# A change to a kernel

A Trainium2 kernel in raw Bass. Each change is traced through the code before it is run; then its result is given, and at the end why.

## The inputs

From the reference program:

~~~python
D_MODEL = 1024
BATCH = 1
SEQ = 512
DEPTH = 1
EPS = 1e-6
HG_HEADS = 8
HG_DK = 128
HG_DV = D_MODEL // HG_HEADS
HG_KW = HG_HEADS * HG_DK
HG_VW = HG_HEADS * HG_DV
HG_CHUNK = 32
CONV_WIDTH = D_MODEL
CONV_K = 31
IN_SIZES = (HG_KW, HG_KW, HG_VW, HG_VW, CONV_WIDTH, CONV_WIDTH, D_MODEL, D_MODEL)
IN_SPLITS = tuple(int(s) for s in np.cumsum(IN_SIZES)[:-1])
N_IN = sum(IN_SIZES)
PEER_HEADS = 8
PEER_NKEYS = 128
PEER_EXPERTS = PEER_NKEYS * PEER_NKEYS
PEER_DQ = 256
PEER_TOPK = 16
PEER_BLOCK = 128
DEPTH_2 = 2
N_MIXERS = 3
HEAD_DIM = 64
BLOCK = 128
D_FF = 4 * D_MODEL
A_HEADS = D_MODEL // HEAD_DIM
A_GROUPS = ((128, 1, 6), (512, 4, 5), (2048, 16, 5))
B_HEADS = D_MODEL // (2 * HEAD_DIM)
C_HEADS = D_MODEL // HEAD_DIM
C_KV_HEADS = 4
C_GROUP = C_HEADS // C_KV_HEADS
GRID_W = 64
ROPE_THETA = 10000.0
AXIS_ROPE_DIM = HEAD_DIM // 2
NUM_BUCKETS = 32
REL_MAX_DISTANCE = 1024
REL_BIAS_HEADS = A_HEADS
_drawn_inputs = setup_inputs
def setup_inputs(seed=0):
    out = dict(first_inputs(seed))
    for name, value in second_inputs(seed + 1).items():
        if name != "x":
            out[name + "_2"] = value
    return out
def setup_inputs(seed=0):
    import zlib
    import numpy as np
    out = dict(_drawn_inputs(seed))
    spreads = {}
    factors = {'ada_b': 2.876,
     'norm1_g': 6.731,
     'hg_norm_g': 8.0,
     'conv_b': 7.927,
     'conv_ln_g': 8.0,
     'conv_ln_b': 8.0,
     'norm2_g': 6.133,
     'norm_mix_g_2': 4.848,
     'norm_final_g_2': 8.237,
     'b_lambda_2': 4.903,
     'b_subln_g_2': 46.441,
     'norm_mlp_g_2': 3.424}
    for name, (base, spread) in spreads.items():
        noise = np.random.default_rng([zlib.crc32(name.encode()), seed]).standard_normal(out[name].shape)
        drawn = base * np.exp(spread * noise) if base else spread * noise
        out[name] = jnp.asarray(drawn.astype(out[name].dtype))
    for name, factor in factors.items():
        out[name] = (out[name] * factor).astype(out[name].dtype)
    return out
~~~

## The kernel

This version passes the check below. Parts that the changes do not touch are left out, as marked.

~~~python
from contextlib import ExitStack, contextmanager
import numpy as np
import concourse.bass as bass
from concourse import mybir
from concourse.alu_op_type import AluOpType as ALU
P = 128
T = 512
D = 1024
KT = D // P
TT = T // P
EPS = 1e-6
HEADS = 8
CONV_K = 31
LEVELS = (64, 32, 16, 8, 4, 2, 1)
PEER_HEADS, NKEYS, TOPK = 8, 128, 16
# ... lines 16 to 19 left out
GROUPS = 16
# ... lines 21 to 26 left out
BANKS = 4
Q_ADA1, Q_HEADS, Q_GATES, Q_WA, Q_WB, Q_WOUT, Q_WQ, Q_PEER = 0, 2, 6, 10, 11, 12, 13, 15
Q_QKV_A, Q_WO_A, Q_MLP_A = 47, 50, 51
Q_QKV_B, Q_WO_B, Q_MLP_B, Q_END = 59, 62, 63, 71
N_SPLIT = 8 * (Q_END - Q_HEADS)
COLS = {}
_n = 0
for _name, _w in (("c", 8), ("ada_b", 48), ("norm1", 8), ("lb0", 8), ("lb1", 8), ("hgn", 8), ("conv_w", 8 * CONV_K),
                  ("conv_b", 8), ("ln_g", 8), ("ln_b", 8), ("norm2", 8), ("final", 8), ("mix0", 8), ("mix1", 8),
                  ("mlp0", 8), ("mlp1", 8), ("final2", 8), ("subln", 1)):
    COLS[_name] = _n
    _n += _w
NCOLS = _n
# ... lines 40 to 45 stand in the diff
    def value(self):
        v = self.count
# ... lines 48 to 50 left out
    def mark(self, ins):
        ins.then_inc(self.sem, 1)
        self.count += 1
    def wait(self):
        self.eng.wait_ge(self.sem, self.value())
    def done(self, ins):
        self.mark(ins)
        self.wait()
# ... lines 59 to 64 left out
    def loop(self, n, per):
        at = self.count
        with self.eng.Fori(0, n) as i:
            self.regs.append((i, per))
            yield i
            self.regs.pop()
        assert self.count - at == per, (self.count - at, per)
        self.count = at + n * per
def build(nc, panels, xT, cols, consts, lmask, keysT, oh, rel, blam, ada_rest, outT, gdram, adram, btab, strips_dram):
# ... lines 74 to 77 left out
    v_, s_, g_, t_ = nc.vector, nc.scalar, nc.gpsimd, nc.tensor
    ctx = ExitStack()
    with ctx:
# ... lines 81 to 87 left out
        def sem(name):
            return ctx.enter_context(nc.semaphore(name))
        ps = ctx.enter_context(nc.psum_tensor("ps", [P, 8, 512], F32))
        hT = sb("hT", [P, KT, T])
        BF16 = mybir.dt.bfloat16
        uT, uT_r = both("uT", [P, KT, T])
        ring, ring_r = both("ring", [P, RING, KT, P])
        high_w = sb("high_w", [P, RING, KT, P], F32R)
        sq, sq_r = both("sq", [P, KT, T])
        st = sb("st", [P, 4, T])
        ms, sr, rt, rstd = (st[:, n, :] for n in range(4))
        cc = sb("cc", [P, NCOLS])
        cst = sb("cst", [P, 2 * P])
        ones = sb("ones", [P, P])
        act_out = sb("act_out", [P, 1, T])
        rbs = sb("rbs", [35, 16])
        ada = sb("ada", [P, 48])
        small = sb("small", [P, 96])
# ... lines 106 to 108 left out
        parts = [sb(f"part{n}", [P, KT, T], F32R) for n in range(4)]
# ... lines 110 to 132 left out
        ulo = part_x
# ... lines 134 to 174 left out
        crep = slotT[:].rearrange("p a b -> p (a b)")[:, 0:256]
        hid = [parts[2 * par:2 * par + 2] for par in range(2)]
# ... lines 177 to 183 stand in the diff
        pt = view(22272, 2, TT, T)
        qs = sq[:, 3:5, :]
        ks = sq[:, 5:7, :]
        vf = view(22272, 2, T)
# ... lines 188 to 201 left out
        bank_free = [sem(f"bank_free{i}") for i in range(BANKS)]
        x_in, c_in, in_ready = sem("x_in"), sem("c_in"), sem("in_ready")
        cols_in, tabs_in, row_sb = sem("cols_in"), sem("tabs_in"), sem("row_sb")
        dve_step, ones_set = sem("dve_step"), sem("ones_set")
        sq_ready, u_ready = sem("sq_ready"), sem("u_ready")
        stat_done, rs_ms, rs_sqrt = sem("stat_done"), sem("rs_ms"), sem("rs_sqrt")
# ... lines 208 to 216 left out
        lvl_done, lvl_evac, v_free = sem("lvl_done"), sem("lvl_evac"), sem("v_free")
        o_copied, osq_ready, og_ready = sem("o_copied"), sem("osq_ready"), sem("og_ready")
# ... lines 219 to 225 stand in the diff
        hot_ready, gmm_done, g_evac, g_out = (sem(n) for n in (
            "hot_ready", "gmm_done", "g_evac", "g_out"))
        a_out = sem("a_out")
        a_in = [sem(f"a_in{i}") for i in range(4)]
        vt_done, vt_sb = sem("vt_done"), sem("vt_sb")
# ... lines 231 to 239 left out
        o_high, zeps_set = sem("o_high"), sem("zeps_set")
        b_high, b_out, b_log = sem("b_high"), sem("b_out"), sem("b_log")
# ... lines 242 to 244 left out
        def col(name, k=0):
            return cc[:, COLS[name] + k:COLS[name] + k + 1]
        @block.sync
        def _(sp):
            for j in range(RING):
                sp.dma_start(ring[:, j], panels[j]).then_inc(w_slot[j], 16)
            with sp.Fori(0, 8 * Q_END // RING - 1) as i:
# ... lines 252 to 258 stand in the diff
        def _(pe):
            not_split = [8 * Q_HEADS]
            def start_panel(q8, j, split, unit=8):
                if unit == 4:
                    pe.wait_ge(lo_ready, q8 * 4 + (j + 1 - not_split[0]))
                    pe.wait_ge(bank_free[j], q8 * 1 + 0)
# ... lines 265 to 269 left out
                if not (isinstance(q8, int) and q8 * 2 + j // BANKS == 0):
                    pe.wait_ge(bank_free[j % BANKS], q8 * 2 + j // BANKS)
            def panel(q8, j, x, n=T, unit=8, ready=None):
                split = isinstance(x, tuple)
                start_panel(q8, j, split, unit)
                out = ps[:, j % BANKS, 0:n]
                for k in range(KT):
                    if ready:
                        pe.wait_ge(ready[0], ready[1] + k + 1)
                    if split:
                        wh, wl = (w[:, j % RING, k, :] for w in (high_w, ring_r))
                        xh, xl = (part[:, k, :] for part in x)
                        t_.matmul(out, wh, xh, start=(k == 0), stop=False)
                        t_.matmul(out, wh, xl, start=False, stop=False)
                        last = t_.matmul(out, wl, xh, start=False, stop=(k == KT - 1))
                    else:
                        last = t_.matmul(out, ring[:, j % RING, k, :], x[:, k, 0:n], start=(k == 0), stop=(k == KT - 1))
                last.then_inc(gemm_done, 1)
# ... lines 288 to 298 left out
            def stat(idx, tiles, ready, at):
                if idx:
                    pe.wait_ge(rs_ms, idx)
                for k, tile in enumerate(tiles):
                    pe.wait_ge(ready, at + k + 1)
# ... lines 304 to 322 stand in the diff
                for half in range(2):
                    last = t_.matmul(ps[0:16, 2 * tab + half, :], rbs[:], ohs[:, tab, half * 512:half * 512 + 512],
# ... lines 325 to 363 left out
            def head_level(h, hh, n):
                bank = 7 if n % 2 == 0 else 5
# ... lines 366 to 463 left out
            for tt in range(TT):
# ... lines 465 to 471 left out
                with pe.Fori(0, 4) as c:
                    for j in range(4):
                        for par in range(2):
# ... lines 475 to 477 left out
                            for k in range(4):
                                last = t_.matmul(ps[:, 6 + par, k * P:(k + 1) * P], brng[:, 4 * par + k, :],
                                                 arng[:, 4 * par + k, :], start=True, stop=True)
                            last.then_inc(gmm_done, 1)
                        panel(c + (2 * Q_PEER + PER_TILE * tt + 3), j, (uT_r, sq_r), unit=4)
            with pe.Fori(0, 2 * GROUPS - PER_TILE * TT) as i:
# ... lines 484 to 492 stand in the diff
                    panel(q, j, tuple(hid[par]))
# ... lines 494 to 500 stand in the diff
                    up(i * 4 + (q8 + 3))
                    down(s, i * 4 + (q8 + 4), 1, i * 2 + 1)
                e = q8 + 2 * groups - 3
                up(e)
                down(s, e + 1, 0, groups - 2)
                down(s, e + 2, 1, groups - 1, 5 if s == 1 else 7)
            q = Q_PEER + GROUPS
            down(0, q, 0, 0)
            with pe.Fori(0, GROUPS // 2 - 1) as i:
# ... lines 510 to 521 stand in the diff
                        pe.wait_ge(vt_sb, 8 * s + j - 1)
                    for tt in range(TT):
                        last = t_.transpose(ps[:, 4 + j % 2, tt * P:(tt + 1) * P], vf[:, j % 2, tt * P:(tt + 1) * P], ident)
                    last.then_inc(vt_done, 1)
# ... lines 526 to 531 left out
                for b in range(BANKS):
                    pe.wait_ge(bank_free[b], 2 * (q_qkv + 3))
# ... lines 534 to 547 left out
                def weighted(n, par, hh, u, kt):
# ... lines 549 to 552 left out
                    ins = t_.matmul(ps[:, 6 + (hh if s == 0 else 0), :], vs[:, par, kt, :], pt[:, hh if s == 0 else par, kt, :],
# ... lines 554 to 601 left out
                else:
# ... lines 603 to 607 left out
                    for kt in range(TT):
# ... lines 609 to 621 stand in the diff
        @block.scalar
        def _(act):
            act.dma_start(cc[:], cols).then_inc(cols_in, 16)
            for dst, src in ((ohs, oh), (rbs[:], rel)):
                act.dma_start(dst, src).then_inc(tabs_in, 16)
            act.dma_start(hT[:], xT).then_inc(x_in, 16)
            for dst, src in ((lam, blam), (cst[:], consts), (lm, lmask)):
                act.dma_start(dst, src).then_inc(c_in, 16)
            def taken(q8, j):
                act.wait_ge(gemm_done, q8 * 8 + (j + 1))
            def high(q8, j):
# ... lines 633 to 635 left out
                s_.activation(high_w[:, j % RING], ring[:, j % RING], ACT.Copy).then_inc(hi_ready, 1)
            def root(idx, n):
                s_.activation(small[:, 94:95], ones[:, 0:1], ACT.Abs_reciprocal_sqrt).then_inc(warm, 1)
# ... lines 639 to 666 stand in the diff
                if r == 0:
                    act.wait_ge(ada_evac, 2)
                for k in range(KT):
                    act.wait_ge(upre, n + k + 1)
                    if r < 2:
                        ins = s_.activation(uT_r[:, k, :], sq[:, k, :], ACT.Identity, bias=ada[:, 24 * r + k:24 * r + k + 1])
                    else:
                        ins = s_.activation(uT_r[:, k, :], sq[:, k, :], ACT.Copy)
                    ins.then_inc(x_high, 1)
            act.wait_ge(cols_in, 16)
            s_.activation(small[:, 0:8], cc[:, COLS["c"]:COLS["c"] + 8], ACT.Silu).then_inc(silu_c, 1)
# ... lines 678 to 680 left out
            for n in range(4):
                s_.activation(gtab[:, n // 2, (n % 2) * 512:(n % 2) * 512 + 512], ps[0:16, n, :], ACT.Copy, scale=-1.0).then_inc(tab_sb, 1)
# ... lines 683 to 687 left out
            for half in range(2):
                s_.activation(ada_row[:, T * half:T * half + T], ps[0:1, 6 + half, :], ACT.Copy).then_inc(row_sb, 1)
# ... lines 690 to 842 left out
            for tt in range(TT):
# ... lines 844 to 851 left out
                with act.Fori(0, 4) as c:
                    for j in range(4):
                        for par in range(2):
                            act.wait_ge(gmm_done, tt * 32 + c * 8 + (2 * j + par + 3))
                            s_.activation(gbuf[:, :, bass.ds(c * 32 + (8 * j + 4 * par), 4)].rearrange("p i t -> p t i"),
                                          ps[:, 6 + par, :].rearrange("p (a b) -> p a b", a=4), ACT.Copy).then_inc(g_evac, 1)
# ... lines 858 to 867 left out
            def fetch(m8, j, first=False):
                if not first:
                    act.wait_ge(hid_ready[0], m8 * 8 + (j - 3))
                act.dma_start(gel[:, j % 4:j % 4 + 1, :], adram[bass.ds(m8 * 8 + j, 1)].rearrange("n p t -> p n t")
                              if not isinstance(m8, int) else adram[8 * m8 + j:8 * m8 + j + 1].rearrange("n p t -> p n t"))\
# ... lines 873 to 878 stand in the diff
                    s_.activation(gel[:, j % 4, :], ps[:, j % BANKS, :], ACT.Relu).then_inc(bank_free[j % BANKS], 1)
                    high(q, j + 3)
            def down(q):
                for j in range(8):
                    taken(q, j)
                    high(q, j + 3)
# ... lines 885 to 913 left out
            act.wait_ge(a_out, 16 * (8 * GROUPS) + 16)
            for j in range(4):
                fetch(1, j)
            q = Q_PEER + GROUPS
            stored_down(q, 0, 0)
            with act.Fori(0, GROUPS // 2 - 2) as i:
                stored_down(i * 2 + (q + 1), i * 2 + 1, 1)
                stored_down(i * 2 + (q + 2), i * 2 + 2, 0)
# ... lines 922 to 947 stand in the diff
                if s == 0:
# ... lines 949 to 956 left out
                def turned(to, u, qt):
                    act.wait_ge(a["tr_done"], u * 4 + (qt + 1))
                    s_.activation(pt[:, to, :, qt * P:(qt + 1) * P],
                                  ps[:, 4 + qt % 2, :].rearrange("p (a b) -> p a b", a=TT), ACT.Copy).then_inc(a["pt_ready"], 1)
# ... lines 961 to 965 left out
                def out_a(n, hh, u):
                    act.wait_ge(a["av_done"], u * 1 + 1)
                    rows = slice(64 * hh, 64 * hh + 64)
                    s_.activation(qT[rows, bass.ds(n, 1), :] if not isinstance(n, int) else qT[rows, n:n + 1, :],
                                  ps[rows, 6 + hh, :], ACT.Copy).then_inc(a["o_ready"], 1)
                def copied_b(u):
                    act.wait_ge(a["av_done"], u + 1)
                    s_.activation(sq[:, 1 + u % 2, :], ps[:, 6, :], ACT.Copy).then_inc(a["o_ready"], 1)
                    act.wait_ge(a["o_ready"], u + 2)
                    act.wait_ge(stat_done, u + RS_B)
                    s_.activation(sq[:, 0, :], sq[:, 1 + u % 2, :], ACT.Square).then_inc(bsq_ready, 1)
                def root_b(u):
                    act.wait_ge(rs_ms, u + (RS_B + 1))
                    s_.activation(sr[:], ms[:], ACT.Ln).then_inc(b_log, 1)
                    act.wait_ge(b_log, u + 1)
# ... lines 981 to 987 stand in the diff
                        if more:
# ... lines 989 to 999 left out
                def stage_qk(n, par):
                    sl = slice(n, n + 1) if isinstance(n, int) else bass.ds(n, 1)
                    s_.activation(qs[:, par:par + 1, :], qT[:, sl, :], ACT.Copy).then_inc(a["staged"], 1)
                    s_.activation(ks[:, par:par + 1, :], kT[:, sl, :], ACT.Copy).then_inc(a["staged"], 1)
                def stage_v(n, par):
                    vsl = slice(n * P, n * P + P) if isinstance(n, int) else bass.ds(n * P, P)
                    s_.activation(vs[:, par], vtok[:, :, vsl], ACT.Copy).then_inc(a["v_staged"], 1)
# ... lines 1007 to 1026 left out
                for b in range(BANKS):
                    act.wait_ge(bank_free[b], 2 * (q_qkv + 3))
                act.wait_ge(vt_sb, 8 * s + 8)
                if s == 0:
# ... lines 1031 to 1045 left out
                    act.wait_ge(a["lse"], 3)
                    s_.activation(zs[:, 1], zs[:, 0], ACT.Exp).then_inc(a["lse"], 1)
# ... lines 1048 to 1054 stand in the diff
                    for n in range(B_HEADS):
                        round_b(n)
                    root_b(6)
                    high_b(6)
                    copied_b(7)
                    root_b(7)
# ... lines 1061 to 1073 stand in the diff
        def _(ve):
            S = Steps(ve, dve_step)
            def taken(q8, j):
                ve.wait_ge(gemm_done, q8 * 8 + (j + 1))
            def evacuated(q8, j):
# ... lines 1079 to 1109 stand in the diff
                    scaled(r, k, gain)
                if r in SPLIT_NORM:
                    low_x(r)
            v_.memset(ones[:], 1.0).then_inc(ones_set, 1)
# ... lines 1114 to 1120 left out
            v_.tensor_tensor(lbt[:, 8:16], l1, lbt[:, 16:24], ALU.subtract).then_inc(lb_sem, 1)
            def bounds():
# ... lines 1123 to 1125 left out
                S.done(v_.tensor_tensor(small[:, 8:16], lbt[:, 0:8], lbt[:, 16:24], ALU.mult))
                S.done(v_.tensor_scalar(small[:, 16:24], small[:, 8:16], -1.0, 1.0, ALU.mult, ALU.add))
                ve.wait_ge(c_in, 16 * 3)
                for n in range(2):
                    S.done(v_.tensor_tensor_reduce(out=lamt[:], in0=lam[:, 2 * n, :], in1=lam[:, 2 * n + 1, :], scale=1.0, scalar=0.0,
# ... lines 1131 to 1136 stand in the diff
            def ada_bias(first):
                return cc[:, COLS["ada_b"] + first:COLS["ada_b"] + first + 8] if isinstance(first, int) \
                    else cc[:, bass.ds(first + COLS["ada_b"], 8)]
            def ada_out(nth, bank, done=None):
                ve.wait_ge(ada_done, nth * 1 + 1 if done is None else done)
                to = ada[:, 8 * nth:8 * nth + 8] if isinstance(nth, int) else ada[:, bass.ds(nth * 8, 8)]
                v_.tensor_tensor(to, ps[:, bank, 0:8], ada_bias(nth * 8), ALU.add).then_inc(ada_evac, 1)
            ve.wait_ge(silu_c, 1)
            for n in (*range(8), *range(8, 16, 2)):
# ... lines 1146 to 1148 left out
                if k == 0:
                    ins = v_.tensor_scalar(ada_front[:, s, :], rows, small[:, 0:1], None, ALU.mult)
                else:
                    ve.wait_ge(gemm_done, n)
                    ins = v_.scalar_tensor_tensor(out=ada_front[:, s, :], in0=rows, scalar=small[:, k:k + 1], in1=ada_front[:, s, :],
                                                  op0=ALU.mult, op1=ALU.add)
                ins.then_inc(gemm_done, 1)
# ... lines 1156 to 1188 left out
            def ada_add(h, hh, n):
                ve.wait_ge(ada_in[n % 2], h * 32 + 16 * (n // 2 + 1))
                k = 4 * hh + n
                for half in range(2):
                    part = ada_in_buf[n % 2][:, 0, T * half:T * half + T]
                    if k == 0:
                        ins = v_.tensor_scalar(ada_sum[half], part, small[:, 0:1], None, ALU.mult)
                    else:
                        if half == 0:
                            ve.wait_ge(ada_used, h * 4 + n)
                        ins = v_.scalar_tensor_tensor(out=ada_sum[half], in0=part, scalar=small[:, k:k + 1], in1=ada_sum[half],
                                                      op0=ALU.mult, op1=ALU.add)
                ins.then_inc(ada_used, 1)
            def head(h, hh, q8, before=True, sets=None):
# ... lines 1203 to 1209 left out
                for n in range(TT):
                    ins = v_.tensor_tensor_scan(out=bb[:, n * P:(n + 1) * P], data0=ones[:], data1=lf[:, n * P:(n + 1) * P],
# ... lines 1212 to 1236 left out
                def level_out(n):
# ... lines 1238 to 1242 left out
                    bank = 7 if n % 2 == 0 else 5
# ... lines 1244 to 1329 left out
            def residual(q8, j, gain=None):
                taken(q8, j)
                if gain is not None:
                    ins = v_.scalar_tensor_tensor(out=hT[:, j, :], in0=ps[:, j % BANKS, :], scalar=ada[:, gain + j:gain + j + 1],
                                                  in1=hT[:, j, :], op0=ALU.mult, op1=ALU.add)
                else:
                    ins = v_.tensor_tensor(hT[:, j, :], ps[:, j % BANKS, :], hT[:, j, :], ALU.add)
                ins.then_inc(bank_free[j % BANKS], 1)
# ... lines 1338 to 1347 left out
            for tt in range(TT):
                for hp in range(16):
                    if tt == 0:
                        ve.wait_ge(sc_sb, hp + 1)
                    ins = best(qpeer[:, hp, tt * P:(tt + 1) * P], srep[:], sc16[:, hp, :], ix16u[:, hp, :])
# ... lines 1353 to 1393 left out
            def tile(s, g, j, par, stored=False):
# ... lines 1395 to 1397 left out
                    other = gi[:, par, j, :]
                else:
# ... lines 1400 to 1417 stand in the diff
                    down(s, i * 4 + (q8 + 4))
# ... lines 1419 to 1425 stand in the diff
                    residual(q, j, 40)
            for j in range(8):
                tile(0, 0, j, 0, stored=True)
            q = Q_PEER + GROUPS
            stored_down(q, 0, 0)
# ... lines 1431 to 1441 stand in the diff
                    else:
                        ve.wait_ge(strip_in[s][hh], n * 16 + 16)
# ... lines 1444 to 1450 left out
                def scale(n, par, hh, qt):
# ... lines 1452 to 1500 left out
                if s == 0:
# ... lines 1502 to 1510 left out
                    v_.tensor_tensor(zs[:, 0], zs[:, 0], gm[:, 0, :].unsqueeze(1).broadcast_to([P, A_HEADS, TT]), ALU.subtract).then_inc(a["lse"], 1)
# ... lines 1512 to 1525 left out
                    for k in range(KT):
                        g0, g1 = group_of[2 * k], group_of[2 * k + 1]
                        if g0 == g1:
                            v_.tensor_tensor(qT[:, k, :], qT[:, k, :], ps[:, 5 + g0, :], ALU.mult).then_inc(weighed, 1)
                        else:
                            v_.tensor_tensor(qT[0:64, k, :], qT[0:64, k, :], ps[0:64, 5 + g0, :], ALU.mult)
# ... lines 1532 to 1540 stand in the diff
                        for qt in range(TT):
                            unit(0, 0, hh, qt)
                    for n in range(B_HEADS):
                        round_b(n)
# ... lines 1545 to 1562 stand in the diff
        def _(po):
            for s in (v_free, og_ready, gmm_done, g_evac, att[0]["pt_ready"], att[1]["pt_ready"], att[0]["o_ready"]):
                po.sem_inc(s, 2)
            for s in bank_free:
# ... lines 1567 to 1571 left out
            def low(i, j):
                po.wait_ge(hi_ready, i * RING + (j + 1))
                g_.tensor_tensor(ring_r[:, j], ring[:, j], high_w[:, j], ALU.subtract).then_inc(lo_ready, 1)
            def second_attention():
                a = att[1]
                for b in range(BANKS):
                    po.wait_ge(bank_free[b], 2 * Q_WO_B)
# ... lines 1579 to 1593 left out
            def stage_qk(a, n):
                g_.tensor_copy(qs[:, n % 2, :], qT[:, n, :]).then_inc(a["staged"], 1)
                g_.tensor_copy(ks[:, n % 2, :], kT[:, n, :]).then_inc(a["staged"], 1)
            def stage_v(a, n):
# ... lines 1598 to 1604 stand in the diff
                    low(i, j)
# ... lines 1606 to 1612 left out
def lay_out(inputs):
# ... lines 1614 to 1617 left out
    def hidden(up, down, groups):
        up = up.reshape(groups, 8, P, KT, P)
# ... lines 1620 to 1625 left out
    ada = np.asarray(f["ada_w"][0]).reshape(KT, P, 6, 1024).transpose(2, 0, 1, 3).reshape(48, P, 1024)
# ... lines 1627 to 1632 left out
    up = f["peer_u"][0].reshape(NKEYS, P, KT, P).transpose(0, 3, 2, 1)
    up, down = (w.reshape(16, 8, P, KT, P) for w in (up, pan(f["peer_v"][0])))
# ... lines 1635 to 1649 left out
    s_, t_ = np.arange(P)[:, None], np.arange(P)[None, :]
# ... lines 1651 to 1691 left out
~~~

## The check

Each version is built for the chip and then run in the instruction-level simulator with its race detector on. The run must end, and the outputs must be finite and agree with the reference within bounds. A version can fail by a data race, a semaphore race, a deadlock, NaN or inf, wrong values, a read of memory that it has not written, or a refusal by the build. The simulator fills memory that was never written with NaN and refuses most reads of bytes that still belong to an earlier tile. The race detector takes semaphore waits and drains, with what follows from them, as order. Queue order serves between TensorE's matmuls and transposes, except in the row-tile case below; on another engine it does not order a compute instruction's write after an earlier compute instruction's read, whatever the distance. It also counts as data races, when nothing orders them, two engines on one PSUM bank and 32-partition quadrant, reads included; two matmuls from different row tiles of one tiling mode into one bank and quadrant; and two Pool instructions in which different Q7 cores both read or both write the same 16 partitions, the cores being counted from each operand's start partition. A wait on an engine's compute instruction covers its earlier compute instructions. Most reads of SBUF or PSUM bytes last written under another tensor's name are refused, padding included.

## Change 1, to the kernel above

~~~diff
--- before.py
+++ after.py
@@ -40,6 +40,7 @@
 RS_NORM = (0, 10, 11, 12, 13, 14, 23, 24)
 RS_HEAD, RS_LN, RS_B = 1, 9, 15
 SPLIT_NORM = {0: 0, 1: 1, 3: 2, 4: 3, 5: 4, 6: 5}
+FOLDED = {3: 0, 4: 16, 5: 23, 6: 30}
 class Steps:
     def __init__(self, eng, sem):
         self.eng, self.sem, self.count, self.regs = eng, sem, 0, []
@@ -177,7 +178,7 @@
         gel = view(16384, 4, T)
         gi = view(18432, 2, KT, T)
         qT, kT = (view(4096 * n, KT, T) for n in range(2))
-        qT_r = parts[0]
+        qT_r, kT_r = parts[:2]
         vtok = view(8192, TT, D)
         pb = view(12288, 2, 2, TT, T)
         strip = view(20480, 2, STRIP)
@@ -219,7 +220,7 @@
         cv_ready, mean_done, xc_ready, cvn_ready, cvs_ready = (sem(n) for n in (
             "cv_ready", "mean_done", "xc_ready", "cvn_ready", "cvs_ready"))
         m_ready, lnsq_ready, upre = sem("m_ready"), sem("lnsq_ready"), sem("upre")
-        x_high, warm = sem("x_high"), sem("warm")
+        x_high, warm, sq_used = sem("x_high"), sem("warm"), sem("sq_used")
         sc_done, sc_sb, ky_in = sem("sc_done"), sem("sc_sb"), sem("ky_in")
         gate_in, gate_exp, slot_ready, slot_tr = (sem(n) for n in (
             "gate_in", "gate_exp", "slot_ready", "slot_tr"))
@@ -252,7 +253,7 @@
                 for j in range(RING):
                     sp.wait_ge(gemm_done, i * RING + (j + 1))
                     sp.dma_start(ring[:, j], panels[i * RING + (RING + j)]).then_inc(w_slot[j], 16)
-            sp.wait_ge(u_ready, 64)
+            sp.wait_ge(u_ready, 56)
             sp.dma_start(outT, sq[:]).then_inc(out_done, 16)
             sp.wait_ge(out_done, 16)
         @block.tensor
@@ -304,19 +305,28 @@
                     last = t_.matmul(ps[:, 4, :], ones[:], tile, start=(k == 0), stop=(k == len(tiles) - 1))
                 last.then_inc(stat_done, 1)
             def normed(r):
-                return u_ready, KT * r
+                return u_ready, KT * (SPLIT_NORM[r] if r < 7 else 6)
             def square_sum(r, k):
-                if k == 0 and r:
+                if k == 0:
                     pe.wait_ge(rs_ms, RS_NORM[r])
-                pe.wait_ge(sq_ready, KT * r + k + 1)
-                ins = t_.matmul(ps[:, 4, :], ones[:], sq[:, k, :], start=(k == 0), stop=(k == KT - 1))
+                if r == 2:
+                    for n in range(2):
+                        pe.wait_ge(sq_ready, KT * r + 2 * k + n + 1)
+                        ins = t_.matmul(ps[:, 4 + n, :], ones[:], st[:, 1 + (2 * k + n) % 3, :], start=(k == 0), stop=(k == KT - 1))
+                        ins.then_inc(stat_done if k == KT - 1 else sq_used, 1)
+                    return
+                pe.wait_ge(sq_ready, KT * (r + (r > 2) - (r > 3)) + k + 1)
+                src = st[:, 1 + k % 3, :] if r in FOLDED else sq[:, k, :]
+                ins = t_.matmul(ps[:, 4, :], ones[:], src, start=(k == 0), stop=(k == KT - 1))
                 if k == KT - 1:
                     ins.then_inc(stat_done, 1)
+                elif r in FOLDED:
+                    ins.then_inc(sq_used, 1)
             def behind(r, j):
                 if j >= 2:
                     square_sum(r, j - 2)
             def norm(r):
-                for k in range(0 if r in (0, 3) else KT - 2, KT):
+                for k in range(KT - 2, KT):
                     square_sum(r, k)
             pe.wait_ge(tabs_in, 32)
             for tab in range(2):
@@ -484,9 +494,11 @@
                 for j in range(4):
                     panel(i + (2 * Q_PEER + PER_TILE * TT), j, (uT_r, sq_r), unit=4)
             pe.wait_ge(g_evac, 130)
-            def up(q, ready=None):
+            def up(q, r=None):
                 for j in range(8):
-                    panel(q, j, (uT_r, sq_r), ready=None if j else ready)
+                    panel(q, j, (uT_r, sq_r), ready=normed(r) if r and j == 0 else None)
+                    if r and j == 0:
+                        norm(r)
             def down(s, q, par, g, r=None):
                 pe.wait_ge(hid_ready[s], g * 8 + 8)
                 for j in range(8):
@@ -494,7 +506,7 @@
                     if r:
                         behind(r, j)
             def hidden(s, q8, groups):
-                up(q8, normed(4 if s == 1 else 6))
+                up(q8, 4 if s == 1 else 6)
                 with pe.Fori(0, groups // 2 - 1) as i:
                     up(i * 4 + (q8 + 1))
                     down(s, i * 4 + (q8 + 2), 0, i * 2)
@@ -510,12 +522,12 @@
                 down(0, i * 2 + (q + 1), 1, i * 2 + 1)
                 down(0, i * 2 + (q + 2), 0, i * 2 + 2)
             down(0, q + GROUPS - 1, 1, GROUPS - 1, 2)
-            norm(2)
             def attention(s, r, q_qkv, q_wo):
                 a = att[s]
-                norm(r)
                 for j in range(16):
                     panel(q_qkv + j // 8, j % 8, (uT_r, sq_r), ready=None if j else normed(r))
+                    if j == 0:
+                        norm(2 if s == 0 else 5)
                 def token_major(j):
                     pe.wait_ge(bank_free[j % BANKS], 2 * (q_qkv + 2) + j // BANKS + 1)
                     if 8 * s + j >= 2:
@@ -609,13 +621,11 @@
                         weighted(7, 1, 0, 7, kt)
                     bstat(7)
                 for j in range(8):
-                    panel(q_wo, j, (uT_r, qT_r), ready=None if j else (a["oT_ready"], 0))
+                    panel(q_wo, j, (kT_r, qT_r), ready=None if j else (a["oT_ready"], 0))
                     behind(4 if s == 0 else 6, j)
             attention(0, 3, Q_QKV_A, Q_WO_A)
-            norm(4)
             hidden(1, Q_MLP_A, 4)
             attention(1, 5, Q_QKV_B, Q_WO_B)
-            norm(6)
             hidden(2, Q_MLP_B, 4)
             norm(7)
         LAST = {1: Q_WOUT, 2: Q_PEER + 31, 4: Q_WO_A, 5: Q_MLP_A + 7, 6: Q_WO_B, 7: Q_MLP_B + 7}
@@ -639,28 +649,46 @@
                 act.wait_ge(warm, n + 1)
                 act.wait_ge(rs_ms, idx + 1)
                 s_.activation(rt[:], ms[:], ACT.Abs_reciprocal_sqrt).then_inc(rs_sqrt, 1)
+            def residual_done(r, k):
+                act.wait_ge(bank_free[k % BANKS], 2 * LAST[r] + k // BANKS + 1)
             def square(r, k):
-                if k == 0:
-                    if r:
-                        act.wait_ge(stat_done, RS_NORM[r])
-                    else:
+                if r == 0:
+                    if k == 0:
                         act.wait_ge(x_in, 16)
-                if r == 3:
-                    act.wait_ge(u_ready, KT * 2 + k + 1)
-                elif r:
-                    act.wait_ge(bank_free[k % BANKS], 2 * LAST[r] + k // BANKS + 1)
-                s_.activation(sq[:, k, :], hT[:, k, :], ACT.Square).then_inc(sq_ready, 1)
+                else:
+                    residual_done(r, k)
+                if r == 2:
+                    for n in range(2):
+                        m = 2 * k + n
+                        if m >= 3:
+                            act.wait_ge(sq_used, m - 2)
+                        s_.activation(st[:, 1 + m % 3, :], hT[:, k, :], ACT.Square, scale=col("final", k) if n else 1.0)\
+                          .then_inc(sq_ready, 1)
+                    return
+                if r in FOLDED and k >= 3:
+                    act.wait_ge(sq_used, FOLDED[r] - 2 + k - 2)
+                s_.activation(st[:, 1 + k % 3, :] if r in FOLDED else sq[:, k, :], hT[:, k, :], ACT.Square).then_inc(sq_ready, 1)
+            GAIN = {4: "mlp0", 5: "mix1", 6: "mlp1"}
+            def high_of(r, k):
+                residual_done(2 if r == 3 else r, k)
+                s_.activation(uT_r[:, k, :], hT[:, k, :], ACT.Copy, scale=small[:, 64 + k:65 + k] if r == 3 else col(GAIN[r], k))\
+                  .then_inc(x_high, 1)
             def last_before(r, q):
                 for j in range(KT):
                     taken(q, j)
                     high(q, j + 3)
                     if j:
+                        if r in (2, 4, 5, 6):
+                            high_of(3 if r == 2 else r, j - 1)
                         square(r, j - 1)
+                if r in (2, 4, 5, 6):
+                    high_of(3 if r == 2 else r, KT - 1)
+                    square(r, KT - 1)
             def norm(r):
-                for k in range(0 if r in (0, 3) else KT - 1, KT):
+                for k in range(0 if r == 0 else KT - 1, KT):
                     square(r, k)
                 root(RS_NORM[r], r + (r >= 1))
-                if r in SPLIT_NORM and r:
+                if r == 1:
                     high_x(r)
             def high_x(r):
                 n = KT * SPLIT_NORM[r]
@@ -873,6 +901,8 @@
                    .then_inc(a_in[j % 4], 16)
             def up(s, q, g, par, first=False):
                 for j in range(8):
+                    if first and j == 1:
+                        root(RS_NORM[4 if s == 1 else 6], 5 if s == 1 else 7)
                     taken(q, j)
                     if not (first and j < 4):
                         act.wait_ge(hid_ready[s], g * 8 + (j - 3))
@@ -922,26 +952,19 @@
             stored_down(q + GROUPS - 3, GROUPS - 3, 1)
             stored_down(q + GROUPS - 2, GROUPS - 2, 0, more=False)
             last_before(2, Q_PEER + 31)
-            norm(2)
             def attention(s, r, q_qkv):
                 a = att[s]
-                norm(r)
                 def token_major(j):
                     act.wait_ge(vt_done, 8 * s + j + 1)
                     s_.activation(vtok[:, :, j * P:(j + 1) * P], ps[:, 4 + j % 2, :].rearrange("p (a b) -> p a b", a=TT),
                                   ACT.Copy).then_inc(vt_sb, 1)
                 for j in range(24):
                     taken(q_qkv, j)
-                    if j < 8:
-                        ins = s_.activation(qT[:, j, :], ps[:, j % BANKS, :], ACT.Copy, scale=-0.125)
-                    elif j < 16:
-                        ins = s_.activation(kT[:, j - 8, :], ps[:, j % BANKS, :], ACT.Copy)
-                    else:
-                        if j >= 18:
-                            act.wait_ge(vt_done, 8 * s + j - 17)
-                        ins = s_.activation(vf[:, j % 2, :], ps[:, j % BANKS, :], ACT.Copy)
-                    ins.then_inc(bank_free[j % BANKS], 1)
                     high(q_qkv, j + 3)
+                    if j == 0:
+                        root(RS_NORM[2 if s == 0 else 5], 3 if s == 0 else 6)
+                    if j == 1 and s == 0:
+                        root(RS_NORM[3], 4)
                     if j > 16:
                         token_major(j - 17)
                 token_major(7)
@@ -981,7 +1004,7 @@
                     s_.activation(rt[:], sr[:], ACT.Exp, scale=-0.5).then_inc(rs_sqrt, 1)
                 def high_b(u):
                     act.wait_ge(b_out, u + 1)
-                    s_.activation(uT_r[:, u, :], act_out[:, 0, :], ACT.Copy).then_inc(b_high, 1)
+                    s_.activation(kT_r[:, u, :], act_out[:, 0, :], ACT.Copy).then_inc(b_high, 1)
                 def round_b(n):
                     more = n + 1 < B_HEADS
                     for e in range(2 * TT):
@@ -1048,7 +1071,7 @@
                     out_a(7, 1, 15)
                     for k in range(KT):
                         act.wait_ge(weighed, k + 1)
-                        s_.activation(uT_r[:, k, :], qT[:, k, :], ACT.Copy).then_inc(o_high, 1)
+                        s_.activation(kT_r[:, k, :], qT[:, k, :], ACT.Copy).then_inc(o_high, 1)
                 else:
                     exps(0, 0, 0)
                     exps(0, 0, 1)
@@ -1061,13 +1084,11 @@
                     high_b(7)
             attention(0, 3, Q_QKV_A)
             last_before(4, Q_WO_A)
-            norm(4)
             hidden(1, Q_MLP_A, 4)
             act.wait_ge(lb_sem, 3)
             s_.activation(lamc[:, 0:2], lamc[:, 0:2], ACT.Exp).then_inc(lb_sem, 1)
             attention(1, 5, Q_QKV_B)
             last_before(6, Q_WO_B)
-            norm(6)
             hidden(2, Q_MLP_B, 4)
             norm(7)
         @block.vector
@@ -1079,31 +1100,48 @@
                 ve.wait_ge(bank_free[j % BANKS], q8 * 2 + (j // BANKS + 1))
             def carry_waits():
                 ve.sem_inc(carried, 1)
-            def newton(idx):
+            def newton(idx, out=rstd):
                 ve.wait_ge(rs_sqrt, idx * 1 + 1)
-                S.done(v_.scalar_tensor_tensor(out=rstd[:], in0=rt[:], scalar=-0.5, in1=rt[:], op0=ALU.mult, op1=ALU.mult))
-                S.done(v_.tensor_tensor(rstd[:], rstd[:], ms[:], ALU.mult))
-                S.done(v_.scalar_tensor_tensor(out=rstd[:], in0=rstd[:], scalar=1.5, in1=rt[:], op0=ALU.add, op1=ALU.mult))
-            def rsqrt(idx, width, bank=4):
+                S.done(v_.scalar_tensor_tensor(out=out[:], in0=rt[:], scalar=-0.5, in1=rt[:], op0=ALU.mult, op1=ALU.mult))
+                S.done(v_.tensor_tensor(out[:], out[:], ms[:], ALU.mult))
+                S.done(v_.scalar_tensor_tensor(out=out[:], in0=out[:], scalar=1.5, in1=rt[:], op0=ALU.add, op1=ALU.mult))
+            def rsqrt(idx, width, bank=4, out=rstd):
                 ve.wait_ge(stat_done, idx * 1 + 1)
                 v_.tensor_scalar(ms[:], ps[:, bank, :], 1.0 / width, EPS, ALU.mult, ALU.add).then_inc(rs_ms, 1)
-                newton(idx)
+                newton(idx, out)
             def split_to(high, low, src):
                 S.done(v_.tensor_scalar(high, src, 1.0, None, ALU.mult))
                 return v_.tensor_tensor(low, src, high, ALU.subtract)
             def scaled(r, k, gain):
-                v_.scalar_tensor_tensor(out=(hT if r == 2 else sq)[:, k, :], in0=hT[:, k, :], scalar=gain(k),
+                v_.scalar_tensor_tensor(out=sq[:, k, :], in0=hT[:, k, :], scalar=gain(k),
                                         in1=rstd[:], op0=ALU.mult, op1=ALU.mult).then_inc(upre if r in SPLIT_NORM else u_ready, 1)
             def low_x(r):
                 for k in range(KT):
                     ve.wait_ge(x_high, KT * SPLIT_NORM[r] + k + 1)
-                    if r < 2:
-                        ins = v_.scalar_tensor_tensor(out=(sq_r if r else ulo)[:, k, :], in0=sq[:, k, :],
-                                                      scalar=ada[:, 24 * r + k:24 * r + k + 1], in1=uT_r[:, k, :],
-                                                      op0=ALU.add, op1=ALU.subtract)
-                    else:
-                        ins = v_.tensor_tensor(sq_r[:, k, :], sq[:, k, :], uT_r[:, k, :], ALU.subtract)
-                    ins.then_inc(u_ready, 1)
+                    v_.scalar_tensor_tensor(out=(sq_r if r else ulo)[:, k, :], in0=sq[:, k, :],
+                                            scalar=ada[:, 24 * r + k:24 * r + k + 1], in1=uT_r[:, k, :],
+                                            op0=ALU.add, op1=ALU.subtract).then_inc(u_ready, 1)
+            GAIN = {4: "mlp0", 5: "mix1", 6: "mlp1"}
+            def low_of(r, k):
+                ve.wait_ge(x_high, KT * SPLIT_NORM[r] + k + 1)
+                v_.scalar_tensor_tensor(out=sq_r[:, k, :], in0=hT[:, k, :],
+                                        scalar=small[:, 64 + k:65 + k] if r == 3 else col(GAIN[r], k), in1=uT_r[:, k, :],
+                                        op0=ALU.mult, op1=ALU.subtract).then_inc(u_ready, 1)
+            def residuals(q, gain, r=None):
+                for j in range(8):
+                    residual(q, j, gain)
+                    if r in FOLDED and j:
+                        low_of(r, j - 1)
+                if r in FOLDED:
+                    low_of(r, 7)
+            def norms_2_3():
+                ve.wait_ge(stat_done, RS_NORM[3] + 1)
+                rsqrt(RS_NORM[2], D, out=sr)
+                S.done(v_.tensor_tensor(ms[:], sr[:], sr[:], ALU.mult))
+                S.done(v_.scalar_tensor_tensor(out=ms[:], in0=ps[:, 5, :], scalar=1.0 / D, in1=ms[:], op0=ALU.mult, op1=ALU.mult))
+                v_.tensor_scalar(ms[:], ms[:], EPS, None, ALU.add).then_inc(rs_ms, 1)
+                newton(RS_NORM[3])
+                S.done(v_.tensor_tensor(rstd[:], rstd[:], sr[:], ALU.mult))
             def norm(r, gain):
                 rsqrt(RS_NORM[r], D)
                 for k in range(KT):
@@ -1131,6 +1169,9 @@
                                                    op0=ALU.mult, op1=ALU.add, accum_out=lamc[:, n:n + 1]))
                 v_.tensor_scalar(subc[:], col("subln"), 1.0 - LAMBDA_INIT, None, ALU.mult).then_inc(lb_sem, 1)
             def gain_of(r):
+                if r == 1:
+                    S.done(v_.tensor_tensor(small[:, 64:72], cc[:, COLS["final"]:COLS["final"] + 8], cc[:, COLS["mix0"]:COLS["mix0"] + 8],
+                                            ALU.mult))
                 name = "norm1" if r == 0 else "norm2"
                 S.done(v_.tensor_scalar(small[:, 48:56], ada[:, 24 * r + 8:24 * r + 16], 1.0, None, ALU.add))
                 S.done(v_.tensor_tensor(small[:, 24 + 8 * r:32 + 8 * r], small[:, 48:56], cc[:, COLS[name]:COLS[name] + 8], ALU.mult))
@@ -1400,18 +1441,19 @@
                     other = gel[:, j % 4, :]
                 if stored:
                     ve.wait_ge(a_in[j % 4], g * 32 + 16 * (j // 4 + 1))
+                if s:
+                    S.done(v_.tensor_tensor(gel[:, j % 4, :], gel[:, j % 4, :], rstd[:], ALU.mult))
                 S.done(v_.tensor_tensor(gel[:, j % 4, :], gel[:, j % 4, :], other, ALU.mult))
                 split_to(hid[par][0][:, j, :], hid[par][1][:, j, :], gel[:, j % 4, :]).then_inc(hid_ready[s], 1)
             def up(s, q, g, par):
                 for j in range(8):
                     evacuated(q, j)
                     tile(s, g, j, par)
-            def down(s, q):
-                for j in range(8):
-                    residual(q, j, 40 if s == 0 else None)
+            def down(s, q, r=None):
+                residuals(q, 40 if s == 0 else None, r)
             def hidden(s, q8, groups):
                 up(s, q8, 0, 0)
-                with S.loop(groups // 2 - 1, 32) as i:
+                with S.loop(groups // 2 - 1, 48 if s else 32) as i:
                     up(s, i * 4 + (q8 + 1), i * 2 + 1, 1)
                     down(s, i * 4 + (q8 + 2))
                     up(s, i * 4 + (q8 + 3), i * 2 + 2, 0)
@@ -1419,7 +1461,7 @@
                 e = q8 + 2 * groups - 3
                 up(s, e, groups - 1, 1)
                 down(s, e + 1)
-                down(s, e + 2)
+                down(s, e + 2, 5 if s == 1 else None)
             def stored_down(q, g, par):
                 for j in range(8):
                     tile(0, g + 1, j, 1 - par, stored=True)
@@ -1431,11 +1473,29 @@
             with S.loop(GROUPS // 2 - 1, 32) as i:
                 stored_down(i * 2 + (q + 1), i * 2 + 1, 1)
                 stored_down(i * 2 + (q + 2), i * 2 + 2, 0)
-            down(0, q + GROUPS - 1)
-            norm(2, lambda k: col("final", k))
-            def attention(s, r):
+            down(0, q + GROUPS - 1, 3)
+            norms_2_3()
+            def attention(s, q_qkv):
                 a = att[s]
-                norm(r, lambda k: col("mix0" if s == 0 else "mix1", k))
+                if s:
+                    rsqrt(RS_NORM[5], D)
+                for j in range(24):
+                    taken(q_qkv, j)
+                    bank = ps[:, j % BANKS, :]
+                    if j < 8:
+                        ins = v_.scalar_tensor_tensor(out=qT[:, j, :], in0=bank, scalar=-0.125, in1=rstd[:], op0=ALU.mult, op1=ALU.mult)
+                    elif j < 16:
+                        ins = v_.tensor_tensor(kT[:, j - 8, :], bank, rstd[:], ALU.mult)
+                    else:
+                        if j >= 18:
+                            ve.wait_ge(vt_done, 8 * s + j - 17)
+                        ins = v_.tensor_tensor(vf[:, j % 2, :], bank, rstd[:], ALU.mult)
+                    ins.then_inc(bank_free[j % BANKS], 1)
+                    if s == 0 and j == 7:
+                        for k in range(KT):
+                            S.mark(v_.scalar_tensor_tensor(out=hT[:, k, :], in0=hT[:, k, :], scalar=col("final", k), in1=sr[:],
+                                                           op0=ALU.mult, op1=ALU.mult))
+                        S.wait()
                 def strip_wait(n, hh):
                     if isinstance(n, int):
                         ve.wait_ge(strip_in[s][hh], 16 * (n + 1))
@@ -1532,9 +1592,9 @@
                             v_.tensor_tensor(qT[64:P, k, :], qT[64:P, k, :], ps[64:P, 5 + g1, :], ALU.mult).then_inc(weighed, 1)
                         if k:
                             ve.wait_ge(o_high, k)
-                            v_.tensor_tensor(qT_r[:, k - 1, :], qT[:, k - 1, :], uT_r[:, k - 1, :], ALU.subtract).then_inc(a["oT_ready"], 1)
+                            v_.tensor_tensor(qT_r[:, k - 1, :], qT[:, k - 1, :], kT_r[:, k - 1, :], ALU.subtract).then_inc(a["oT_ready"], 1)
                     ve.wait_ge(o_high, KT)
-                    v_.tensor_tensor(qT_r[:, 7, :], qT[:, 7, :], uT_r[:, 7, :], ALU.subtract).then_inc(a["oT_ready"], 1)
+                    v_.tensor_tensor(qT_r[:, 7, :], qT[:, 7, :], kT_r[:, 7, :], ALU.subtract).then_inc(a["oT_ready"], 1)
                 else:
                     for hh in range(2):
                         strip_wait(0, hh)
@@ -1545,18 +1605,16 @@
                     for u in (6, 7):
                         mean_b(u)
                         out_b(u)
-            attention(0, 3)
-            for j in range(KT):
-                residual(Q_WO_A, j)
-            norm(4, lambda k: col("mlp0", k))
+            attention(0, Q_QKV_A)
+            residuals(Q_WO_A, None, 4)
+            rsqrt(RS_NORM[4], D)
             hidden(1, Q_MLP_A, 4)
             ve.wait_ge(lb_sem, 4)
             S.done(v_.tensor_tensor(lamc[:, 2:3], lamc[:, 1:2], lamc[:, 0:1], ALU.subtract))
             S.done(v_.tensor_scalar(lamc[:, 3:4], lamc[:, 2:3], -LAMBDA_INIT, None, ALU.add))
-            attention(1, 5)
-            for j in range(KT):
-                residual(Q_WO_B, j)
-            norm(6, lambda k: col("mlp1", k))
+            attention(1, Q_QKV_B)
+            residuals(Q_WO_B, None, 6)
+            rsqrt(RS_NORM[6], D)
             hidden(2, Q_MLP_B, 4)
             norm(7, lambda k: col("final2", k))
         @block.gpsimd
@@ -1598,7 +1656,7 @@
                 g_.tensor_copy(vs[:, n % 2], vtok[:, :, n * P:(n + 1) * P]).then_inc(a["v_staged"], 1)
             def low_b(a, u):
                 po.wait_ge(b_high, u + 1)
-                g_.tensor_tensor(qT_r[:, u, :], act_out[:, 0, :], uT_r[:, u, :], ALU.subtract).then_inc(a["oT_ready"], 1)
+                g_.tensor_tensor(qT_r[:, u, :], act_out[:, 0, :], kT_r[:, u, :], ALU.subtract).then_inc(a["oT_ready"], 1)
             at_b = 8 * (Q_WO_B - Q_HEADS) // RING
             with po.Fori(0, at_b) as i:
                 for j in range(RING):
~~~

### Trace

1. The hunks, in the diff's order.
 - `FOLDED` offsets; `kT_r = parts[1]`; new semaphore `sq_used`; final `u_ready` wait 64 to 56.
 - PE: `normed` and `square_sum` renumbered. Squares for r=2,4,5,6 come from `st[:, 1..3]`, and r=2 sums into banks 4 and 5. `norm` is moved behind the first following panel; `q_wo` reads `kT_r, qT_r`.
 - ACT: `square` writes `st`; `high_of` writes `uT_r` from `hT`. `root` calls move into `up` and `attention`; QKV evacuation leaves ACT.
 - DVE: `low_of`, `residuals`, `norms_2_3`; QKV evacuation times `rstd`; `tile` multiplies by `rstd`; loop count 48; `small[:, 64:72]`.
 - Pool: `low_b` reads `kT_r`.

2. Algebra. Norm 2 followed by norm 3 gives h·final·sr, then ·mix0·rstd3. `norms_2_3` forms ms = sum((h·final)²)/D · sr² + EPS from bank 5, then `rstd*sr`. The split operand is h·`small[64+k]` = h·final·mix0, and the evacuation multiplies by the product. `hT` becomes h·final·sr at j==7. For r=4,5,6 the operand is h·gain and the output is scaled by rstd. ReLU commutes with a positive rstd, and `tile` scales `gel` before `other`, which is `gel` itself for s>0. The values agree.

3. `u_ready`: r=0,1 give 16; `low_of` for 3,4,5,6 reaches 48; norm 7 reaches 56. `normed(3)` waits 17..24 and `normed(6)` 41..48. `x_high` follows the same SPLIT_NORM offsets. The final wait of 56 is exact.

4. `sq_ready`: 16 after r=1. r=2 adds 16, and PE waits 16+2k+n+1, up to 32. For r=4 the base is 8·(4+1-1)=32, r=5 40, r=6 48, r=7 56. All match.

5. `sq_used`: r=2 gives 14, since the two k=7 matmuls raise `stat_done`. m=3 waits 1, m=15 waits 13 (matmul m=12). r=4, k=3: 16-2+1=15, its own first matmul; k=7: 19, matmul k=4. r=4 ends at 21, and r=5, k=3 waits 22; it ends at 28, and r=6, k=3 waits 29. Each wait names the matmul that read the slot three squares before.

6. Can r=2 deadlock? ACT at j=7 does square(2,6), needing `sq_used` 11, matmul (5,0), which PE issues in `behind(2,7)`. That closes. Then ACT issues `high_of(3,7)` before square(2,7). PE's panel 0 of QKV needs u_ready 24, hence `low_of(3,7)`, hence x_high 24, which ACT has already given. PE then runs square_sum(2,6), raising `sq_used` to 13 at n=0, which releases m=15. The k=7 pair raises `stat_done` to 12 and 13; DVE waits 13, then 12. No cycle.

7. Roots. DVE writes `ms`, rs_ms=12. ACT at j=0 has taken panel 0, and root(11,3) gives rs_sqrt=12. DVE finishes newton into `sr`, then rs_ms=13. ACT at j=1 needs panel 1, which PE can run in bank 1 without DVE. Root(12,4) follows. Panel 4 waits for DVE's evacuation 0, after both roots. The warm indices 3,4,5,6,7 keep the old sequence. In `up`, root at j==1 waits rs_ms 14, which follows PE's `norm(4)` behind panel 0.

8. Do squares in `st[1..3]` trample `sr`, `rt`, `rstd`? The first square of each norm waits for `bank_free` from a DVE residual, after every DVE use of the old values, among them the `hT` scaling and the QKV evacuations before WO_A, all `tile` calls before the last down, `out_b` before WO_B. In the other direction `rt` is written after rs_ms, itself after the final `stat_done`, so PE has read every square. For r=2 the opening `wait_ge(stat_done, RS_NORM[3]+1)` does this before `sr` is written.

9. The removed ACT wait on `stat_done` at k==0 guarded `sq` for r=1 and r=7. `residual_done` depends on a `gemm_done` later in PE order than those readers. The Trainium skill states that MATMULs complete in program order, so it closes.

10. `uT_r` and `sq_r` are overwritten during WO and the last down. The panels that read their old contents are all earlier; WO now reads `kT_r`. For `kT_r` over `kT`: ACT writes slice u after unit u's output, behind PE's use of the staged copy of slice u. Pool's `low_b` still waits `b_high`. In s==0 the writes come after `weighed`.

11. QKV evacuation on DVE. One PSUM input each, output in SBUF, `rstd` in SBUF: legal. `vf` has the `vt_done` wait from j=18. ACT and PE wait `bank_free` at 2*(q_qkv+3) before using q and k. Bank 4/5 reads of the norms precede `bank_free`, which the transposes wait for. The `hT` rescale at j==7 reads and writes after `stat_done` 13, so ACT's squares and copies are done; `S.done` steps cover DVE's own earlier reads, and `S.wait()` covers the writes.

12. Loop counts: `tile` with s>0 has three `S.done`; 16 tiles give 48. With s==0, two give 32. Both match.

13. PE `norm` now always starts at KT-2, so is r=0 still summed fully? The call for r=0 is in left-out lines; a plain `norm(0)` there would drop six squares. ACT's `norm` keeps its r==0 case while PE's drops both it and the `and r` guard, which fits a separate hidden loop. The printed lines do not decide. Hidden uses of `small[:, 64:72]` and of `kT`'s region are likewise unseen.

14. Operands: `ACT.Copy` and `ACT.Square` take a `[P,1]` scale; the Trainium skill's activation tables page allows scale as a per-partition pointer whatever the table. A rank-matched `st[:, n, :]` feeds the matmul as fp32 against fp32 `ones`, like `sq`.

15. Weighing: counts, lifetimes and algebra close. The riskiest new access is the reuse of `sr`/`rt`/`rstd` as square slots, closed by `residual_done` and by the leading `stat_done` wait in `norms_2_3`. The residual doubt is the unseen r=0 call. The forecast is a pass.

Verdict before the run: it passes the check (chance of passing: 75 in 100).

### Result

The version passed the check. It also gave the right result on a Trainium2 chip.

## Why change 1 passed

A near version failed with a data race:

~~~text
RaceCondition: Single-core race (core 0)
WRITE(st) without proper synchronization with prior op READ(st) which is PE instruction #10320, but this WRITE is only synchronized with PE instructions through #10319.
Prior Instruction I-5317 :  PE Matmult wait:S[sq_ready]>=32 out=[dt.float32@ps_set+2560:[[4096, 128], [1, 512]]] in=[dt.float32@st_set+512:[[2048, 128], [1, 512]], dt.float32@ones_set:[[128, 128], [1, 128]]] start_tensor_calc=False stop_tensor_calc=True tile_size=(128, 128) tile_position=(0, 0)  update:S[stat_done]++1
[cut]
~~~

From that version to this one:

~~~diff
--- before.py
+++ after.py
@@ -1136,6 +1136,6 @@
                     low_of(r, 7)
             def norms_2_3():
+                ve.wait_ge(stat_done, RS_NORM[3] + 1)
                 rsqrt(RS_NORM[2], D, out=sr)
-                ve.wait_ge(stat_done, RS_NORM[3] + 1)
                 S.done(v_.tensor_tensor(ms[:], sr[:], sr[:], ALU.mult))
                 S.done(v_.scalar_tensor_tensor(out=ms[:], in0=ps[:, 5, :], scalar=1.0 / D, in1=ms[:], op0=ALU.mult, op1=ALU.mult))
~~~

`norms_2_3` puts its results into the square slots. `sr` is `st[:, 1]`, and in `square_sum` for r=2 the last square, m = 2*7+1 = 15, is read from `st[:, 1 + 15 % 3, :]`, the same slice. The two k=7 matmuls raise `stat_done` to 12 (bank 4) and 13 (bank 5). `rsqrt(RS_NORM[2], D, out=sr)` itself waits only for 11+1 = 12. The line ahead of it, `ve.wait_ge(stat_done, RS_NORM[3] + 1)`, waits for 13, so the bank-5 matmul has finished reading before `newton` writes `sr`.

The near version put that wait after `rsqrt`. Its message names the matmul into `ps_set+2560` (5*512, bank 5), reading `st_set+512` (`st[:, 1]`), waiting `sq_ready>=32` and updating `stat_done`. The write is ordered only through PE instruction #10319, while the reader is #10320. The printed part of the message does not name the writing instruction; it is likely `newton`'s first write to `out`.

The rule is the message's: a write needs synchronization with the prior read, and a wait covers PE only up to the matmul that raised the awaited count. The other orders close in the code: `sq_used` frees the slot used three squares before, `residual_done` holds each norm's first squares until the DVE residual, and `rt` and then `rstd` are written after `rs_ms`, itself after the final `stat_done`.

The trace in hindsight. Step 8 decided it, with step 6 giving `stat_done` 12 and 13: it named the opening `stat_done` wait as what holds back the write of `sr`, and step 15 ranked that reuse as the riskiest access. The near version's race lies exactly there. Recounting agrees: `sq_ready` 32 at m=15, `sq_used` 14, 21 and 28, `u_ready` 56, and 48 steps per loop.

Step 13 rested on left-out lines about the r=0 call and was rightly left open. The pass settles that the r=0 sum comes out right, though the call itself is not printed. The pass also settles that step's doubts about hidden uses of `small[:, 64:72]` and of `kT`'s region as far as the checked run goes. Step 10's overlap of `kT_r` with `kT` also depends on `view`, which is not printed.

To carry over. When a kernel writes a result into a buffer that also served as rotating matmul input, find which matmul reads that slot last and check that the wait before the write counts that one, not a sibling that finishes one increment earlier.
